# A change to a kernel

A Trainium2 kernel in raw Bass. Each change is traced through the code before it is run; then its result is given, and at the end why.

## The inputs

From the reference program:

~~~python
D_MODEL = 1024
BATCH = 1
SEQ = 256
DEPTH = 1
ATTN_HEADS = 8
HEAD_DIM = D_MODEL // 16
ATTN_WIDTH = ATTN_HEADS * HEAD_DIM
ROPE_DIM = HEAD_DIM // 4
ROPE_THETA = 500000.0
MOBA_BLOCK = 256
MOBA_TOP_K = 3
QUERY_CHUNK = 64
POOL_WINDOWS = (2, 4, 8, 16)
POOL_GROUPS = len(POOL_WINDOWS)
POOL_WIDTH = D_MODEL // 2
POOL_GROUP_DIM = POOL_WIDTH // POOL_GROUPS
N_BRANCHES = 2
IN_WIDTH = 3 * ATTN_WIDTH + POOL_WIDTH + N_BRANCHES * D_MODEL
D_FF = 2816
CONV_WIDTH = 3
EPS = 1e-6
NEG_INF = -1e30
DEPTH_2 = 2
MLA_HEADS = 8
MLA_NOPE = 64
MLA_ROPE = 32
MLA_V = 64
Q_LORA = 384
KV_LORA = 256
ROPE_BASE = 10000.0
DSA_HEADS = 8
DSA_DIM = 64
IDX_HEADS = 8
IDX_DIM = 32
TOPK_MAX = 256
D_MIX = MLA_HEADS * MLA_V + DSA_HEADS * DSA_DIM
N_EXPERTS = 16
N_GROUPS = 4
EXPERTS_PER_GROUP = N_EXPERTS // N_GROUPS
TOP_K_EXPERTS = 2
GROUP_SCORE_K = 2
D_FF_EXPERT = 512
ALPHA = (2.0 * DEPTH_2) ** 0.25
BETA = (8.0 * DEPTH_2) ** -0.25
Q_BLOCK = 128
LN_EPS = 1e-5
RMS_EPS = 1e-6
def setup_inputs(seed=0):
    out = dict(first_inputs(seed))
    for name, value in second_inputs(seed + 1).items():
        if name != "x":
            out[name + "_2"] = value
    return out
def setup_inputs(seed=0):
    import zlib
    import numpy as np
    out = dict(_drawn_inputs(seed))
    spreads = {}
    factors = {'norm_mix_g': 3.395,
     'q_norm_g': 8.0,
     'k_norm_g': 8.0,
     'norm_ffn_g': 2.992,
     'conv_b': 3.099,
     'q_norm_g_2': 8.0,
     'kv_norm_g_2': 8.0,
     'router_bias_2': 4.12}
    for name, (base, spread) in spreads.items():
        noise = np.random.default_rng([zlib.crc32(name.encode()), seed]).standard_normal(out[name].shape)
        drawn = base * np.exp(spread * noise) if base else spread * noise
        out[name] = __import__('jax').numpy.asarray(drawn.astype(out[name].dtype))
    for name, factor in factors.items():
        out[name] = (out[name] * factor).astype(out[name].dtype)
    return out
~~~

## The kernel

This version passes the check below. Parts that the changes do not touch are left out, as marked.

~~~python
from contextlib import ExitStack
import numpy as np
import concourse.bass as bass
from concourse import mybir
F32 = mybir.dt.float32
F32R = mybir.dt.float32r
BF16 = mybir.dt.bfloat16
ACT = mybir.ActivationFunctionType
ALU = mybir.AluOpType
AX = mybir.AxisListType
P = 128
SEQ, D = 256, 1024
HALVES = SEQ // P
DC = D // P
HEADS, HD = 8, 64
# ... lines 16 to 26 left out
QC, KVC = Q_LORA // P, KV_LORA // P
ROPE2 = KR // 2
MLA_D = HD + KR
IDX_HEADS, IDX_D = 8, 32
# ... lines 31 to 40 left out
EXPERTS, EGROUPS, EPG, TOP_E = 16, 4, 4, 2
# ... lines 42 to 54 left out
RING = 3
SLAB = 2048
FM_BANKS = 4
S_QK, S_VU, S_GATE, S_BA, S_BP, S_OUT = 0, 4, 8, 16, 18, 20
# ... lines 59 to 67 left out
DQ_WIDTH = WIDTH // 2
# ... lines 69 to 92 left out
V_G1 = 0
# ... lines 94 to 132 left out
    for half in range(HALVES):
        q = half * P + np.arange(P)
        at = half * SEQ
# ... lines 136 to 157 left out
    both = np.stack([gain, shift]).astype(np.float32)
# ... lines 159 to 161 left out
class Waits:
    def __init__(self, eng, sems):
        self.eng, self.sems, self.count = eng, sems, {}
    def next(self, name, k=1):
        self.count[name] = self.count.get(name, 0) + k
        self.eng.wait_ge(self.sems[name], self.count[name])
    def skip(self, name, k=1):
        self.count[name] = self.count.get(name, 0) + k
    def upto(self, name, n):
        if n > 0:
            self.eng.wait_ge(self.sems[name], n)
def build(nc, A, out):
    ctx = ExitStack()
    with ctx:
        def sb(name, shape, dt=F32):
            return ctx.enter_context(nc.sbuf_tensor(name, shape, dt))
        S = {name: ctx.enter_context(nc.semaphore(name)) for name in SEMAPHORES}
        bank = [ctx.enter_context(nc.psum_tensor(f"bank{i}", [P, 512], F32)) for i in range(8)]
# ... lines 180 to 188 left out
        xs = sb("xs", [P, DC, 2 * SEQ], F32R)
        raw = sb("raw", [P, RING, SLAB])
# ... lines 191 to 193 left out
        with nc.sbuf_tensor("marks", [P, P + 2], BF16) as marks, \
                nc.sbuf_tensor("picked", [P, HALVES * EXPERTS], BF16) as picked:
            pass
        value = sb("value", [P, HALVES, WIDTH])
        with nc.sbuf_tensor("q_r", [P, SLAB], F32R) as q_r, nc.sbuf_tensor("k_r", [P, SLAB], F32R) as k_r:
# ... lines 199 to 201 left out
        with nc.sbuf_tensor("router_gb", [P, 2, DC, EXPERTS], F32) as router_gb:
# ... lines 203 to 206 left out
        with nc.sbuf_tensor("attention_slot", [P, SLAB], F32) as attention_slot:
            pass
        logit = sb("logit", [P, 2, SEQ])
# ... lines 210 to 219 left out
        with nc.sbuf_tensor("hi", [P, RING, SLAB], F32R) as hi, \
                nc.sbuf_tensor("lo", [P, RING, SLAB], F32R) as lo, \
                nc.sbuf_tensor("act_r", [P, 2 * 2 * 2 * SEQ], F32R) as act_r, \
                nc.sbuf_tensor("gates", [P, 2 * DC, SEQ], F32) as gates:
            pass
        with nc.sbuf_tensor("rings", [P, 2 * RING, SLAB], F32), nc.sbuf_tensor("x_t", [P, DC, SEQ], F32) as x_t:
# ... lines 226 to 233 left out
        with nc.sbuf_tensor("low_x", [P, QC + KVC, 2 * SEQ], F32R) as low_x:
# ... lines 235 to 239 left out
        before, one = marks[:, 0:P], marks[:, P:P + 1]
# ... lines 241 to 260 left out
        T_DQ, T_DK, T_IK, T_IQ = 0, 4, 6, 10
        sparse_t = gates[:, 0:12, :]
# ... lines 263 to 293 left out
        def slab_of(tile, n, k):
            return lambda width: tile[:, n % RING, 0:k * width].rearrange("p (k n) -> p k n", k=k)
# ... lines 296 to 308 left out
        def high(n):
            return q_r[:] if apart_from_ring(n) else hi[:, n % RING, :]
        def low(n):
            return k_r[:] if apart_from_ring(n) else lo[:, n % RING, :]
# ... lines 313 to 318 left out
        def wait_raw(eng, n, j=None, per=0):
            eng.wait_ge(S[f"raw_in{n % RING}"], 16 * count(n // RING + 1, j, per // RING))
# ... lines 321 to 336 left out
        def fm_bank(n, low=False):
            return bank[(0 if low else 8 - FM_BANKS) + n % FM_BANKS]
        TURN_B = (5, 2, 3, 4)
        QUP_BANKS = (4, 2)
# ... lines 341 to 346 stand in the diff
        N_STEPS = 2 * HEADS + 3
        def gate_groups_by(step):
            beside = (N_GATE - GATES_ALONE) * GATE_GROUPS - GROUPS_AHEAD - GROUPS_BEHIND
            return GATES_ALONE * GATE_GROUPS + GROUPS_AHEAD + beside * (step + 1) // N_STEPS
        def heads_of(i, part):
            at = part * SEQ
            if i < 2:
                return xs[:, 2 * i:2 * i + 2, at:at + SEQ], bank[6 + i][:].rearrange("p (c t) -> p c t", c=2)
            at += (i - 2) * P
            return xs[:, 4:8, at:at + P], bank[2 + i][:].rearrange("p (c t) -> p c t", c=4)
# ... lines 357 to 360 left out
        def prob_bias(i, keys):
            return spare[:, (i % 4) * SEQ:(i % 4) * SEQ + keys]
# ... lines 363 to 365 left out
        def _(sp):
            def load(n, src, j=None, per=0):
                k, width = src.shape[1], src.shape[2]
                if j is not None or n >= RING:
                    sp.wait_ge(S["lo_done"], count(n - RING + 1, j, per))
                dst = raw[:, n % RING, 0:k * width].rearrange("p (k n) -> p k n", k=k)
# ... lines 372 to 402 left out
            for layer in range(LAYERS):
# ... lines 404 to 423 left out
                def moe_load(m, src):
# ... lines 425 to 431 left out
                    elif m < ATTENTION_SLOT:
                        sp.wait_ge(S["lo_done"], b + L_O + 2 + m - RAW_SLOT)
# ... lines 434 to 475 left out
        def _(pool):
# ... lines 477 to 486 left out
            def slab_low(n, size=SLAB):
                wait_slab(pool, "lo_done", n - 1)
                wait_slab(pool, "hi_done", n)
# ... lines 490 to 493 left out
                ins.then_inc(S["lo_done"], 1)
            spare4 = spare.rearrange("p (i n) -> p i n", i=4)
            def rotate(x1, x2, tmp, shape):
# ... lines 497 to 500 left out
                nc.gpsimd.tensor_tensor(x1, tmp(0), tmp(1), ALU.subtract).then_inc(S["rope_summed"], 1)
# ... lines 502 to 509 left out
            for layer in range(LAYERS):
# ... lines 511 to 538 left out
                for v in range(4):
                    nc.gpsimd.tensor_copy(stage[:, :, 2 + v, IDX_D * v:IDX_D * (v + 1)],
                                          proj[:, :, AT_IK:AT_IK + IDX_D]).then_inc(S["staged"], 1)
# ... lines 542 to 565 left out
        def _(act):
            w = Waits(act, S)
            split = [0]
            def split_hi(n, j=None, per=0, size=SLAB):
                wait_raw(act, n, j, per)
                wait_slot(act, "slab_used", n, j, per)
                nc.scalar.copy(high(n)[:, 0:size], raw[:, n % RING, 0:size]).then_inc(S["hi_done"], 1)
            def split_quarter(n, i):
# ... lines 574 to 578 left out
                if i == 3:
                    ins.then_inc(S["hi_done"], 1)
                    split[0] += 1
            def splits_to(n):
                while split[0] <= min(n, S_END - 1):
# ... lines 584 to 592 left out
                    split[0] += 1
            def first_params():
                loads = [(rows[V_G1:V_BG, :], A["norm_mix_g"][0].rearrange("(c p) -> c p", p=P)),
# ... lines 596 to 619 left out
                    nc.scalar.activation(scratch(i), src, ACT.Square, accum_out=stat[:, 0, i:i + 1])\
                        .then_inc(S["squares_summed"], 1)
            def centred_squares(i):
                w.next("ln_mean_step", 2)
# ... lines 624 to 630 stand in the diff
                    src = fm_bank(fm[0], low)[:, 0:k * SEQ].rearrange("p (c t) -> p c t", c=k)
                    if gain is None:
                        nc.scalar.copy(to[:, b:b + k, 0:SEQ], src).then_inc(S["fm_hi"], 1)
                    else:
                        for c in range(k):
# ... lines 636 to 641 stand in the diff
                def exps(i):
                    act.wait_ge(S["logits"], base + i + 1)
                    w.upto("flipped", base + i - 1)
                    keys = P * (i // HEADS + 1)
                    nc.scalar.activation(prob[:, i % 2, 0:keys], logit[:, i % 2, 0:keys], ACT.Exp,
                                         bias=row_min[:, i:i + 1], scale=-1.0,
                                         accum_out=row_sum[:, i:i + 1]).then_inc(S["probs"], 1)
                def turned(i):
                    act.wait_ge(S["flipped"], base + i + 1)
                    w.upto("weighted", base + i - 1)
                    nk = i // HEADS + 1
                    nc.scalar.copy(prob_t[:, i % 2, 0:nk, :],
# ... lines 654 to 663 left out
            def save_half(n, name, saves):
                wait_slab(act, "slab_used", n)
                for dst, src in saves:
                    nc.scalar.copy(dst, src).then_inc(S[name], 1)
            first_params()
            squares([x[:, i, :] for i in range(HALVES)], lambda i: xn[:, i, :],
                    after=lambda i: act.wait_ge(S[f"x_in{i}"], 16))
# ... lines 671 to 682 stand in the diff
            save_half(S_QK + 3, "qk_saved0", [(qk[:, 0, 512 * i:512 * (i + 1)], bank[i][:]) for i in range(2)])
            splits_to(S_VU + 2)
            table_params()
            splits_to(S_VU + 5)
            save_half(S_VU + 3, "vu_saved0", [(vu[:, 0, 512 * i:512 * (i + 1)], bank[4 + i][:]) for i in range(2)])
            w.next("turned_params")
            nc.scalar.copy(conv[:].rearrange("p t c -> p (t c)"), bank[3][:, 0:(TAPS + 1) * 2 * FFC])\
# ... lines 690 to 704 left out
            for i in range(2):
                nc.scalar.copy(pooled[:, 2 * i:2 * i + 2, :],
# ... lines 707 to 710 left out
            for b in range(2):
                w.next("pairs_turned")
                nc.scalar.copy(q_t[:, 2 * b:2 * b + 2, :], bank[6 + b][:].rearrange("p (c t) -> p c t", c=2))\
# ... lines 714 to 725 left out
            for g in range(GROUPS):
                nc.scalar.activation(xs[:, 4 + g, 0:SEQ], bank[6 + g // 2][:, (g % 2) * SEQ:(g % 2 + 1) * SEQ],
                                     ACT.Copy, scale=vec[:, V_PS + g:V_PS + g + 1]).then_inc(S["mixed_hi"], 1)
# ... lines 729 to 734 left out
            for i in range(4):
                w.next("ab_summed")
                nc.scalar.copy(xs[:, 2 * i:2 * i + 2, 0:SEQ], mix[:, 2 * i:2 * i + 2, :]).then_inc(S["mixed_hi"], 1)
# ... lines 738 to 746 left out
            def ffn_step(n, par, j, jj=None):
                first = jj is None
                split_hi(n + 2, jj, 6)
                for side in (0, 1):
# ... lines 751 to 753 left out
                    for c in range(2):
                        at = j * 2 + side * FFC + c
                        nc.scalar.activation(y[:, side, c, :], bank[side][:, c * SEQ:(c + 1) * SEQ], ACT.Identity,
                                             bias=conv[:, TAPS, bass.ds(at, 1)],
                                             scale=conv[:, 2, bass.ds(at, 1)]).then_inc(S["tap2"], 1)
# ... lines 759 to 762 left out
                if not first:
                    split_hi(n + 4, jj, 6)
                act.wait_ge(S["act_ready"], j + 1)
                nc.scalar.copy(act_s[:, par, :, 0:SEQ], y[:, 1, :, :]).then_inc(S["act_hi"], 1)
# ... lines 767 to 770 left out
            split[0] = S_BLOCK2 + 1
            splits_to(S_BLOCK2 + L_IN + 1)
            earlier = None
            for layer in range(LAYERS):
                b = layer_base(layer)
                feature_major(DC)
# ... lines 777 to 791 left out
                def turned_b(at):
                    act.wait_ge(S["turned_b"], 4 * layer + at + 1)
                    nc.scalar.copy(sparse_t[:, 2 * TURN_B[at]:2 * TURN_B[at] + 2, :],
                                   bank[6][:].rearrange("p (c t) -> p c t", c=2)).then_inc(S["copied_even"], 1)
# ... lines 796 to 804 stand in the diff
                                bank[QUP_BANKS[i]][:, 0:4 * MLA_D].rearrange("p (h d) -> p h d", h=4))])
                feature_major(QC + KVC, lambda c: V_QA + QC * layer + c if c < QC else V_KVA + KVC * layer + c - QC,
                              low=True, to=low_x)
                w.next("gain_sums")
                nc.scalar.copy(route[:, 4, :], bank[6][:, sums_at]).then_inc(S["copied_even"], 1)
# ... lines 810 to 815 left out
                for i in range(N_IDX):
                    idx_relu(i)
# ... lines 818 to 821 left out
                    if i + 1 == IDX_AFTER_UK:
                        save_half(b + L_UK, "kv_saved0",
                                  [(k_up[:, 0, :, 0:HD], bank[0][:].rearrange("p (h d) -> p h d", h=HEADS))])
                    if i + 1 == IDX_AFTER_UV:
                        save_half(b + L_UV, "kv_saved0", [(value[:, 0, :], bank[4][:])])
                for i in range(4):
                    w.next("turned_a")
                    nc.scalar.copy(q_t[:, 2 * i:2 * i + 2, :], q_turned(i)[:].rearrange("p (c t) -> p c t", c=2))\
                        .then_inc(S["copied_q"], 1)
                    w.skip("turned_a")
                def sparse_queries(i):
                    wait_slab(act, "slab_used", b + L_DQ + i)
                    nc.scalar.copy(sparse_t[:, T_DQ + 2 * i:T_DQ + 2 * i + 2, :],
# ... lines 835 to 844 left out
                def heads_high(i):
                    act.wait_ge(S["heads_turned"], 4 * layer + i + 1)
                    dst, src = heads_of(i, 0)
                    nc.scalar.copy(dst, src).then_inc(S["heads_high"], 1)
# ... lines 849 to 863 left out
                def turned_even(half, c):
                    act.wait_ge(S["x_turned"], 8 * layer + 4 * half + 2 * c + 1)
                    dst, src = turned_rows(half, 2 * c)
                    nc.scalar.copy(dst, src).then_inc(S["x_turned_even"], 1)
# ... lines 868 to 873 left out
                def rows_high(half):
                    act.wait_ge(S["rstd_ready"], ROOTS_EARLIER + ROOTS_PER_LAYER * layer + 2 + half)
                    w.next("ln_centred", 2)
                    for i in range(2):
                        nc.scalar.activation(row_chunks(0, half, i), x_chunks(half, i), ACT.Copy,
                                             scale=stat[:, 2, half:half + 1]).then_inc(S["rows_hi"], 1)
# ... lines 880 to 893 left out
                nc.scalar.activation(route[:, 0, :], route[:, 5, :], ACT.Exp, scale=-1.0).then_inc(S["router_exp"], 1)
# ... lines 895 to 897 left out
                def with_gains(dst, src, chunk):
                    gain, shift = (columns[:, layer, 1, g, chunk:chunk + 1] for g in range(2))
# ... lines 900 to 945 left out
                def late_expert(e, t):
# ... lines 947 to 957 left out
                    nc.scalar.activation(late_out[:, 0, :], bank[2][:], ACT.Copy, scale=slot_gate[:, 0:1])\
# ... lines 959 to 965 left out
        def _(dve):
            w = Waits(dve, S)
            split = [0]
            tt = nc.vector.tensor_tensor
            def split_lo(n, j=None, per=0, size=SLAB):
                wait_slab(dve, "hi_done", n, j, per)
                tt(low(n)[:, 0:size], raw[:, n % RING, 0:size], high(n)[:, 0:size].bitcast(F32),
                   ALU.subtract).then_inc(S["lo_done"], 1)
            def splits_to(n):
                while split[0] <= min(n, S_END - 1):
                    m = split[0]
# ... lines 977 to 984 left out
                    split[0] += 1
            def mean_square(parts, eps, signals):
                if signals:
                    w.next("squares_summed", signals)
                for i, (at, k, n) in enumerate(parts):
                    ins = nc.vector.tensor_scalar(stat[:, 1, at:at + k], stat[:, 0, at:at + k], 1.0 / n, eps,
                                                  ALU.mult, ALU.add)
# ... lines 992 to 998 stand in the diff
                    src = fm_bank(fm[0], low)[:, 0:k * SEQ].rearrange("p (c t) -> p c t", c=k)
                    if gain is None:
                        tt(to[:, b:b + k, SEQ:2 * SEQ], src, to[:, b:b + k, 0:SEQ].bitcast(F32), ALU.subtract)\
                            .then_inc(S["fm_lo"], 1)
                    else:
                        for c in range(k):
                            ins = nc.vector.scalar_tensor_tensor(
                                out=to[:, b + c, SEQ:2 * SEQ], in0=src[:, c, :],
                                scalar=vec[:, gain(b + c):gain(b + c) + 1],
# ... lines 1008 to 1013 stand in the diff
                    tt(tmp(dst), a, t, ALU.mult).then_inc(S["rope_products"], 1)
                w.next("rope_products", 4)
                tt(x1, tmp(0), tmp(1), ALU.subtract).then_inc(S["rope_summed"], 1)
                tt(x2, tmp(2), tmp(3), ALU.add).then_inc(S["rope_summed"], 1)
            units = [0]
            def attention(scale, col, sparse=False, before=None, after=None, at_end=None, save_later=False):
                base = units[0]
                def logits(i):
                    half, h = divmod(i, HEADS)
                    keys = P * (half + 1)
                    m = mask[:, half, 0:keys]
                    if sparse:
                        m = prob_bias(i, keys)
                        w.upto("logits", base + i - 3)
                        nc.vector.scalar_tensor_tensor(out=m, in0=dist[:, half, 0:keys],
                                                       scalar=SLOPES[h] / scale, in1=sel_score[:, half, 0:keys],
# ... lines 1030 to 1032 left out
                    w.upto("probs", base + i - 1)
                    nc.vector.tensor_tensor_reduce(logit[:, i % 2, 0:keys], bank[i % 2][:, 0:keys], m, -scale, 3e38,
                                                   ALU.add, ALU.min, row_min[:, i:i + 1]).then_inc(S["logits"], 1)
                def save(half):
# ... lines 1037 to 1041 left out
                    tt(xn[:, half, col:col + WIDTH].rearrange("p (h d) -> p h d", h=HEADS),
# ... lines 1043 to 1063 left out
            def router():
# ... lines 1065 to 1079 left out
                tt(route_pairs[1], other, own, ALU.is_equal).then_inc(S["compared"], 1)
                tt(route_pairs[0], other, own, ALU.is_gt).then_inc(S["compared"], 1)
# ... lines 1082 to 1085 left out
                tt(sums[:, :, 4:6], v[:, :, 0:EPG:2], v[:, :, 1:EPG:2], ALU.add).then_inc(S["vector_step"], 1)
# ... lines 1087 to 1107 left out
            def counted_place():
# ... lines 1109 to 1114 left out
                tt(place, route[:, 4, :], bank[3][:, 0:HALVES * EXPERTS], ALU.add).then_inc(S["vector_step"], 1)
# ... lines 1116 to 1158 left out
            def experts(layer, earlier):
# ... lines 1160 to 1175 left out
                def gated(e):
# ... lines 1177 to 1179 left out
                    tt(act_out(act_e), by_slab(bank[e % 2][SLOTS:P, :]), by_slab(silu_e), ALU.mult).then_inc(S["moe_act_gated"], 1)
# ... lines 1181 to 1202 left out
                for f in (1, 3):
                    moe_wait(dve, layer, "moe_gathered", f + 1)
                    for c in range(2):
                        gain, shift = (columns[:, layer, 1, g, 2 * f + c:2 * f + c + 1] for g in range(2))
# ... lines 1207 to 1228 left out
                def late_expert(e, t):
# ... lines 1230 to 1233 left out
                    for half in range(HALVES):
                        own = place[:, bass.ds(e + EXPERTS * half, 1)].broadcast_to([P, SLOTS])
                        tt(one_hot[:, 0, half, 0, :], iota, own, ALU.is_equal).then_inc(S["late_own"], 1)
                    dve.wait_ge(S["late_own"], t * (2 * HALVES) + 2 * HALVES)
                    for half in range(HALVES):
                        share = route[:, 0, bass.ds(e + EXPERTS * half, 1)].unsqueeze(1).broadcast_to([P, 2, SLOTS])
                        tt(hot_gate[:, 0, half, :].rearrange("p (v s) -> p v s", v=2),
# ... lines 1241 to 1243 left out
                    tt(act_out(act_e), by_slab(bank[1][SLOTS:P, :]), by_slab(silu_e), ALU.mult).then_inc(S["late_gated"], 1)
# ... lines 1245 to 1251 left out
                split[0] += 1
# ... lines 1253 to 1256 left out
            for i in range(HALVES):
                w.next("rstd_ready")
                nc.vector.tensor_scalar(xn[:, i, :], x[:, i, :], stat[:, 2, i:i + 1], None, ALU.mult)\
# ... lines 1260 to 1271 stand in the diff
            w.next("qk_saved1", 2)
            qk_heads = qk.rearrange("p a (h d) -> p (a h) d", d=HD)
            sq = xn[:].rearrange("p a (h d) -> p (a h) d", d=HD)
            n_rows = HALVES * 2 * HEADS
            tt(sq, qk_heads, qk_heads, ALU.mult).then_inc(S["qk_summed"], 1)
# ... lines 1277 to 1283 left out
            tt(qk_heads, qk_heads, stat[:, 2, 0:n_rows].unsqueeze(2).broadcast_to([P, n_rows, HD]), ALU.mult)\
# ... lines 1285 to 1288 left out
            for i in range(2):
# ... lines 1290 to 1292 left out
                gain = head_gain[:, i, :].unsqueeze(1).unsqueeze(1).broadcast_to([P, HALVES, HEADS, HD])
                tt(part, part, gain, ALU.mult).then_inc(S["qk_summed"], 1)
# ... lines 1295 to 1306 left out
            for b in range(2):
                dve.wait_ge(S["pairs_turned"], 3 + b)
                src = bank[4 + b][:].rearrange("p (c t) -> p c t", c=2)
                for odd in range(2):
                    part = slice(HD * odd, HD * (odd + 1))
                    first = 4 * b + odd
                    nc.vector.tensor_copy(k_t[part, first:first + 3:2, :], src[part]).then_inc(S["keys_copied"], 1)
# ... lines 1314 to 1321 left out
            for g in range(GROUPS):
                nc.vector.scalar_tensor_tensor(
                    out=xs[:, 4 + g, SEQ:2 * SEQ], in0=bank[6 + g // 2][:, (g % 2) * SEQ:(g % 2 + 1) * SEQ],
                    scalar=vec[:, V_PS + g:V_PS + g + 1], in1=xs[:, 4 + g, 0:SEQ].bitcast(F32),
                    op0=ALU.mult, op1=ALU.subtract).then_inc(S["mixed_lo"], 1)
# ... lines 1327 to 1332 left out
            def mixed_low(i):
                w.next("mixed_hi")
                tt(xs[:, 2 * i:2 * i + 2, SEQ:2 * SEQ], mix[:, 2 * i:2 * i + 2, :],
                   xs[:, 2 * i:2 * i + 2, 0:SEQ].bitcast(F32), ALU.subtract).then_inc(S["mixed_lo"], 1)
            w.next("gated", 4)
            for i in range(4):
# ... lines 1339 to 1347 left out
                tt(mix[:, 2 * i:2 * i + 2, :], mix[:, 2 * i:2 * i + 2, :], part, ALU.add).then_inc(S["ab_summed"], 1)
            mixed_low(3)
            splits_to(S_FFN)
            def add_to_x(first, half, last):
                for i in range(2):
# ... lines 1353 to 1357 left out
                    tt(part, part, bank[first + 2 * half + i][:], ALU.add).then_inc(S["x_updated"], 1)
# ... lines 1359 to 1375 left out
            def ffn_step(n, par, j, jj=None):
                first = jj is None
# ... lines 1378 to 1396 left out
                tt(y[:, 1, :, :], y[:, 0, :, :], y[:, 1, :, :], ALU.mult).then_inc(S["act_ready"], 1)
# ... lines 1398 to 1406 left out
            split[0] = S_BLOCK2 + 1
# ... lines 1408 to 1411 left out
            for layer in range(LAYERS):
                b = layer_base(layer)
                feature_major(DC)
# ... lines 1415 to 1430 left out
                def turned_b(at):
                    dve.wait_ge(S["turned_b"], 4 * layer + at + 1)
                    nc.vector.tensor_copy(sparse_t[:, 2 * TURN_B[at]:2 * TURN_B[at] + 2, :],
                                          bank[7][:].rearrange("p (c t) -> p c t", c=2)).then_inc(S["copied_odd"], 1)
                score = sel_score
                def idx_add(i):
                    half, h = divmod(i, IDX_HEADS)
                    keys = P * (half + 1)
                    dst = score[:, half, 0:keys]
# ... lines 1440 to 1449 stand in the diff
                    save_half(b + L_QUP + i, "qup_saved1",
                              [(q_up[:, 1, 4 * i:4 * i + 4, 0:MLA_D],
                                bank[QUP_BANKS[i] + 1][:, 0:4 * MLA_D].rearrange("p (h d) -> p h d", h=4))])
                feature_major(QC + KVC, lambda c: V_QA + QC * layer + c if c < QC else V_KVA + KVC * layer + c - QC,
                              low=True, to=low_x)
# ... lines 1455 to 1461 left out
                def causal(half):
                    dst = score[:, half, 0:P * (half + 1)]
                    tt(dst, dst, mask[:, half, 0:P * (half + 1)], ALU.add).then_inc(S["idx_masked"], 1)
                for i in range(N_IDX):
# ... lines 1466 to 1470 left out
                    if i + 1 == IDX_AFTER_UK:
                        save_half(b + L_UK, "kv_saved1",
                                  [(k_up[:, 1, :, 0:HD], bank[1][:].rearrange("p (h d) -> p h d", h=HEADS))])
                    if i + 1 == IDX_AFTER_UV:
                        save_half(b + L_UV, "kv_saved1", [(value[:, 1, :], bank[5][:])])
# ... lines 1476 to 1493 left out
                def selection():
                    w.next("vector_step")
                    for half in range(HALVES):
                        keys = P * (half + 1)
# ... lines 1498 to 1500 left out
                    for half in range(HALVES):
                        keys = P * (half + 1)
# ... lines 1503 to 1507 left out
                def heads_low(i):
                    w.next("heads_high")
                    dst, src = heads_of(i, 1)
                    tt(dst, src, heads_of(i, 0)[0].bitcast(F32), ALU.subtract).then_inc(S["heads_low"], 1)
# ... lines 1512 to 1536 left out
                def variance(half):
# ... lines 1538 to 1540 left out
                    apart, rest = stat[:, 1, 10 + half:11 + half], stat[:, 1, 12 + half:13 + half]
# ... lines 1542 to 1629 left out
                if layer + 1 < LAYERS:
                    wait_slab(dve, "lo_done", b + PER_LAYER)
        @block.tensor
        def _(pe):
            w = Waits(pe, S)
            mm = nc.tensor.matmul
# ... lines 1636 to 1646 left out
            def feature_major(chunks, src, ahead=DC, low=False):
                first = fm[0]
                turned = [ahead]
                for b in range(0, min(chunks, ahead), 2):
                    turn_pair(b, chunks, src, low)
                def chunk_there(c):
                    if c % 2 == 0:
                        if c + ahead == turned[0] < chunks:
                            turn_pair(turned[0], chunks, src, low)
                            turned[0] += 2
                        w.upto("fm_lo", first + c // 2 + 1)
                return chunk_there
            def fm_ready():
                w.upto("fm_lo", fm[0])
# ... lines 1661 to 1671 left out
            def feature_major_by_half(src, there):
                first = fm[0]
                w.upto("fm_lo", first)
                for half in range(HALVES):
                    for c in range(DC):
                        there(half, c)
                        at = (c % 2) * SEQ + half * P
                        ins = turn(fm_bank(first + c // 2)[:, at:at + P], src(c, half))
# ... lines 1680 to 1682 left out
                def chunk_there(c):
                    if c % 2 == 0:
                        w.upto("fm_lo", first + c // 2 + 1)
                return chunk_there
            def products(out_, lhs_hi, lhs_lo, rhs_hi, rhs_lo, first, last):
                mm(out_, lhs_hi, rhs_hi, start=first, stop=False)
# ... lines 1689 to 1695 stand in the diff
                    first, last = open_ and kk == 0, close and kk == slabs * k_per - 1
                    at = half * P
                    a_hi = lhs[:, chunk + kk, at:at + P]
                    a_lo = lhs[:, chunk + kk, SEQ + at:SEQ + at + P]
                    for i, width in enumerate(widths):
                        if columns not in (None, i):
                            continue
                        c0 = sum(widths[:i])
                        ins = products(banks[half][i][:, 0:width], a_hi, a_lo, wh[:, k, c0:c0 + width],
                                       wl[:, k, c0:c0 + width], first, last)
# ... lines 1706 to 1712 stand in the diff
                            ins = chunk_products(s, k, half)
                            if k == k_per - 1 and half == HALVES - 1:
                                ins.then_inc(S["slab_used"], 1)
                            if between:
                                between()
                if apart:
                    last = [(s, k) for s in range(slabs - apart, slabs) for k in range(k_per)]
                    for s, k in last:
                        if k == 0:
                            wait_slab(pe, "lo_done", n + s, j, per)
                        if ready:
                            ready(chunk + s * k_per + k)
                        ins = chunk_products(s, k, 0)
                    ins.then_inc(S["half_out"], 1)
                    for s, k in last:
                        ins = chunk_products(s, k, 1, columns=0)
                    ins.then_inc(S["left_out"], 1)
                    for s, k in last:
                        ins = chunk_products(s, k, 1, columns=1)
                        if k == k_per - 1:
                            ins.then_inc(S["slab_used"], 1)
            def feature_slab(n, k_chunks, columns, banks, chunk=0, j=None, per=0, ready=None):
                wait_slab(pe, "lo_done", n, j, per)
                wh, wl = (slab_of(t, n, k_chunks)(columns) for t in (hi, lo))
                for c in range(columns // P):
                    dst = banks[c // 2][:, (c % 2) * SEQ:(c % 2 + 1) * SEQ]
                    for k in range(k_chunks):
                        if ready and c == 0:
                            ready(chunk + k)
                        x_hi, x_lo = xs[:, chunk + k, 0:SEQ], xs[:, chunk + k, SEQ:2 * SEQ]
                        col = slice(c * P, (c + 1) * P)
                        mm(dst, wh[:, k, col], x_hi, start=k == 0, stop=False)
                        mm(dst, wh[:, k, col], x_lo, start=False, stop=False)
# ... lines 1746 to 1748 left out
            def attention(q, k, v, beside=None):
                base, n = units[0], 2 * HEADS
                def score(i):
# ... lines 1752 to 1754 left out
                    keys = P * (half + 1)
# ... lines 1756 to 1764 left out
                def weigh(i):
                    half, h = divmod(i, HEADS)
                    pe.wait_ge(S["probs_turned"], base + i + 1)
                    for c in range(half + 1):
                        ins = mm(bank[4 + half][:, h * HD:(h + 1) * HD], prob_t[:, i % 2, c, :], v(h, c),
# ... lines 1770 to 1781 left out
            halves4 = [[bank[0], bank[1]], [bank[2], bank[3]]]
            acc = [[bank[4], bank[5]], [bank[6], bank[7]]]
            def busy(n, to):
                for _ in range(n):
                    mm(to[:], zeros[:], zeros[:, 0:1].broadcast_to([P, 512]), start=True, stop=True)
            def open_acc():
                for half in range(HALVES):
                    for i in range(2):
                        mm(acc[half][i][:], zeros[:], zeros[:, 0:1].broadcast_to([P, 512]), start=True, stop=False)
            pe.wait_ge(S["fills_set"], 2)
            busy(14, bank[1])
            w.next("first_in", 16 * N_FIRST)
# ... lines 1794 to 1800 stand in the diff
            pe.wait_ge(S["conv_in"], 16 * N_CONV)
            for t in range(TAPS + 1):
                ins = turn(bank[3][:, t * 2 * FFC:(t + 1) * 2 * FFC], conv_rows[:, t, :])
            ins.then_inc(S["turned_params"], 1)
# ... lines 1805 to 1808 left out
            for g in range(GROUPS):
                dst = bank[4 + g // 2][:, (g % 2) * SEQ:(g % 2 + 1) * SEQ]
                for half in range(HALVES):
                    ins = mm(dst, vu[:, half, WIDTH + g * P:WIDTH + (g + 1) * P], band[:, g, half, :],
# ... lines 1813 to 1817 left out
            for b in range(4):
                for c in range(2):
                    for half in range(HALVES):
                        at = c * SEQ + half * P
                        col = (2 * b + c) * P
                        ins = turn(bank[(6, 7, 4, 5)[b]][:, at:at + P], qk[:, half, col:col + P])
# ... lines 1824 to 1826 left out
            def gates_to(n):
                while gate_group[0] < n:
                    i, part = divmod(gate_group[0], GATE_GROUPS)
                    c, k = divmod(part, DC)
                    if part == 0:
                        wait_slab(pe, "lo_done", S_GATE + i)
                        if i >= GATES_ALONE + 2:
                            pe.wait_ge(S["gates_saved"], 2 * (i - 1))
                    wh, wl = (slab_of(t, S_GATE + i, DC)(256)[:, k, c * P:(c + 1) * P] for t in (hi, lo))
# ... lines 1836 to 1854 left out
            fm_chunk = feature_major(4, lambda c, half: xn[:, half, c * P:(c + 1) * P], ahead=4)
# ... lines 1856 to 1871 left out
            fm_chunk = feature_major_by_half(lambda c, half: xn[:, half, c * P:(c + 1) * P], normed_columns)
            pe.wait_ge(S["fills_set"], 4)
            def down(n, par, j, jj=None, last=False):
                pe.wait_ge(S["act_lo"], j)
                token_major(n, 1, 2, [512, 512], acc, lhs=act_s[:, par], j=jj, per=6, open_=False, close=last,
                            apart=int(last))
# ... lines 1878 to 1891 left out
            for layer in range(LAYERS):
                b = layer_base(layer)
                if layer:
                    fm_chunk = feature_major_by_half(lambda c, half: x[:, half, c * P:(c + 1) * P],
                                                     by_columns(HALVES * (layer - 1)))
                else:
                    w.next("x_updated", 8)
                    fm_chunk = feature_major(DC, lambda c, half: x[:, half, c * P:(c + 1) * P], ahead=4)
                token_major(b + L_IN, 2, IN_CHUNKS[0], [IN_WIDTH] * 2, halves4, ready=fm_chunk, close=False)
                token_major(b + L_IN + 2, 1, IN_CHUNKS[2], [IN_WIDTH] * 2, halves4, chunk=DC - IN_CHUNKS[2], ready=fm_chunk,
                            open_=False)
                token_major(b + L_IN_B, 2, DC // 2, [IN_B_WIDTH], [[bank[6]], [bank[7]]])
                w.next("normed", 2 * HALVES)
                fm_chunk = feature_major(QC + KVC, lambda c, half: xn[:, half, c * P:(c + 1) * P], ahead=4, low=True)
                def sparse_src(c, half):
                    if c < T_IQ:
                        return stage[:, half, c - T_DK, :]
                    return proj[:, half, AT_IQ + (c - T_IQ) * P:AT_IQ + (c - T_IQ + 1) * P]
                def turn_b(at):
                    w.upto(("copied_even", "copied_odd")[at % 2], (5 * layer + 1, 2 * layer)[at % 2] + at // 2)
                    for c in range(2):
                        for half in range(HALVES):
                            col = c * SEQ + half * P
                            ins = turn(bank[6 + at % 2][:, col:col + P], sparse_src(2 * TURN_B[at] + c, half))
# ... lines 1916 to 1923 left out
                def idx_score():
                    i = scored[0]
                    scored[0] += 1
                    if i == 0:
                        w.next("copied_even", 3)
# ... lines 1929 to 1937 stand in the diff
                w.next("pads_zero", 2)
                for k in range(DC):
                    ins = mm(bank[6][:, sums_at].rearrange("p (g e) -> p g e", g=2), const[:, C_ONE:C_ONE + 1].broadcast_to([P, P]),
                             router_gb[:, :, k, :], start=k == 0, stop=k == DC - 1)
                ins.then_inc(S["gain_sums"], 1)
                qup = [[[bank[QUP_BANKS[i] + half]] for half in range(HALVES)] for i in range(2)]
                token_major(b + L_QUP, 1, QC, [4 * MLA_D], qup[0], lhs=low_x, ready=fm_chunk, between=qup_first)
# ... lines 1945 to 1947 left out
                token_major(b + L_QUP + 1, 1, QC, [4 * MLA_D], qup[1], lhs=low_x, between=idx_score)
                token_major(b + L_UK, 1, KVC, [WIDTH], [[bank[0]], [bank[1]]], chunk=QC, lhs=low_x, between=idx_score)
                w.next("qup_saved0")
                w.next("qup_saved1")
                token_major(b + L_UV, 1, KVC, [WIDTH], [[bank[4]], [bank[5]]], chunk=QC, lhs=low_x, between=idx_score)
                while scored[0] < N_IDX:
                    idx_score()
                for name in ("qup_saved0", "qup_saved1", "kv_saved0", "kv_saved1"):
# ... lines 1956 to 1964 stand in the diff
                        asked[0] += 1
                        n = b + L_DQ + s
                        if at == 0:
                            wait_slab(pe, "lo_done", n)
                        wh, wl = (slab_of(t, n, DC)(DQ_WIDTH)[:, k, c * P:(c + 1) * P] for t in (hi, lo))
                        ins = products(bank[6 + s][:, c * SEQ:(c + 1) * SEQ], wh, wl, xs[:, k, 0:SEQ], xs[:, k, SEQ:2 * SEQ],
                                       k == 0, k == DC - 1)
                        if at == 2 * DC - 1:
                            ins.then_inc(S["slab_used"], 1)
                for i in range(4):
                    for src, to, copied in ((q_up, q_turned(i), "copied_q"), (k_up, k_turned(i), "copied_k")):
                        w.upto(copied, 4 * layer + i - 1 if i else 0)
                        for c in range(2):
                            for half in range(HALVES):
                                at = c * SEQ + half * P
                                ins = turn(to[:, at:at + P], src[:, half, 2 * i + c, :])
                        ins.then_inc(S["turned_a"], 1)
                    sparse_queries(GROUPS_BY_TURN[i])
                w.next("kv_saved0")
                w.next("kv_saved1")
# ... lines 1985 to 1997 left out
                def router_products(half, c):
                    for k in range(4 * c, 4 * c + 4):
                        if k % 2 == 0:
                            w.next("x_turned_odd" if k % 4 else "x_turned_even")
                        ins = mm(bank[6 + half][:, 0:EXPERTS], x_t[:, k, half * P:(half + 1) * P],
# ... lines 2003 to 2005 left out
                def out_groups(half, first, end):
                    for g in range(first, end):
# ... lines 2008 to 2018 left out
                        if half == 0 and g % 4 == 0:
                            wait_slab(pe, "lo_done", n)
# ... lines 2021 to 2024 left out
                        wh, wl = (t.rearrange("p (k n) -> p k n", k=2)[:, k, 512 * i:512 * (i + 1)] for t in (high(n), low(n)))
# ... lines 2026 to 2034 left out
                def turn_heads(i):
                    for at, (c, half) in enumerate([(2 * i + c, half) for c in range(2) for half in range(HALVES)] if i < 2
                                                   else [(4 + c, i - 2) for c in range(4)]):
                        to = bank[6 + i if i < 2 else 2 + i]
# ... lines 2039 to 2076 left out
                first, second = (picked[:, EXPERTS * half:EXPERTS * (half + 1)] for half in range(HALVES))
# ... lines 2078 to 2260 left out
~~~

## The check

Each version is built for the chip and then run in the instruction-level simulator with its race detector on. The run must end, and the outputs must be finite and agree with the reference within bounds. A version can fail by a data race, a semaphore race, a deadlock, NaN or inf, wrong values, a read of memory that it has not written, or a refusal by the build. The simulator fills memory that was never written with NaN and refuses most reads of bytes that still belong to an earlier tile. The race detector takes semaphore waits and drains, with what follows from them, as order. Queue order serves between TensorE's matmuls and transposes, except in the row-tile case below; on another engine it does not order a compute instruction's write after an earlier compute instruction's read, whatever the distance. It also counts as data races, when nothing orders them, two engines on one PSUM bank and 32-partition quadrant, reads included; two matmuls from different row tiles of one tiling mode into one bank and quadrant; and two Pool instructions in which different Q7 cores both read or both write the same 16 partitions, the cores being counted from each operand's start partition. A wait on an engine's compute instruction covers its earlier compute instructions. Most reads of SBUF or PSUM bytes last written under another tensor's name are refused, padding included.

## Change 1, to the kernel above

~~~diff
--- before.py
+++ after.py
@@ -341,6 +341,10 @@
         IDX_AFTER_QUP, IDX_AFTER_UK, IDX_AFTER_UV = 6, 10, 14
         N_IDX = HALVES * IDX_HEADS
         GROUPS_BY_TURN = (0, 0, 3, 6)
+        IDX_RING = 4
+        def idx_at(i, keys):
+            col = (i % IDX_RING // 2) * SEQ
+            return bank[6 + i % 2][:, col:col + keys]
         N_GATE, GATE_GROUPS = 8, 2 * DC
         GATES_ALONE = 2
         GROUPS_AHEAD, GROUPS_BEHIND, GROUPS_LAST = 10, 10, 6
@@ -624,7 +628,7 @@
                 nc.scalar.activation(flat[:, i * D:(i + 1) * D], x[:, i, :], ACT.Square, bias=stat[:, 1, 2 + i:3 + i],
                                      accum_out=stat[:, 0, 4 + i:5 + i]).then_inc(S["squares_summed"], 1)
             fm = [0]
-            def feature_major(chunks, gain=None, low=False, to=xs):
+            def feature_major(chunks, gain=None, low=False, to=xs, after_first=None):
                 for b in range(0, chunks, 2):
                     k = min(2, chunks - b)
                     w.next("fm_turned")
@@ -636,6 +640,8 @@
                             nc.scalar.activation(to[:, b + c, 0:SEQ], src[:, c, :], ACT.Copy,
                                                  scale=vec[:, gain(b + c):gain(b + c) + 1]).then_inc(S["fm_hi"], 1)
                     fm[0] += 1
+                    if b == 0 and after_first:
+                        after_first()
             units = [0]
             def attention(after=None):
                 base = units[0]
@@ -671,12 +677,13 @@
             w.next("turned_params")
             nc.scalar.copy(vec[:], bank[0][:, 0:V_N]).then_inc(S["params_copied"], 1)
             w.next("params_copied")
-            wait_raw(act, S_QK)
             first = slice(0, SLAB // 2), slice(SLAB // 2, SLAB)
-            for part, name in zip(first, ("first_high", "hi_done")):
-                nc.scalar.copy(high(S_QK)[:, part], raw[:, S_QK, part]).then_inc(S[name], 1)
-            split[0] += 1
-            feature_major(DC, lambda c: V_G1 + c)
+            def first_slab():
+                wait_raw(act, S_QK)
+                for part, name in zip(first, ("first_high", "hi_done")):
+                    nc.scalar.copy(high(S_QK)[:, part], raw[:, S_QK, part]).then_inc(S[name], 1)
+                split[0] += 1
+            feature_major(DC, lambda c: V_G1 + c, after_first=first_slab)
             splits_to(S_QK + 2)
             gain_params()
             splits_to(S_QK + 5)
@@ -796,9 +803,8 @@
                 def idx_relu(i):
                     keys = P * (i // IDX_HEADS + 1)
                     act.wait_ge(S["idx_scores"], N_IDX * layer + i + 1)
-                    w.upto("idx_added", N_IDX * layer + i - 1)
-                    nc.scalar.activation(logit[:, i % 2, 0:keys], bank[6 + i % 2][:, 0:keys], ACT.Relu,
-                                         scale=IDX_D ** -0.5).then_inc(S["idx_relu"], 1)
+                    at = idx_at(i, keys)
+                    nc.scalar.activation(at, at, ACT.Relu, scale=IDX_D ** -0.5).then_inc(S["idx_relu"], 1)
                 def save_qup(i):
                     save_half(b + L_QUP + i, "qup_saved0",
                               [(q_up[:, 0, 4 * i:4 * i + 4, 0:MLA_D],
@@ -992,7 +998,7 @@
                     if i == len(parts) - 1:
                         ins.then_inc(S["mean_square"], 1)
             fm = [0]
-            def feature_major(chunks, gain=None, low=False, to=xs):
+            def feature_major(chunks, gain=None, low=False, to=xs, after_first=None):
                 for b in range(0, chunks, 2):
                     k = min(2, chunks - b)
                     w.next("fm_hi", 1 if gain is None else k)
@@ -1008,6 +1014,8 @@
                                 in1=to[:, b + c, 0:SEQ].bitcast(F32), op0=ALU.mult, op1=ALU.subtract)
                         ins.then_inc(S["fm_lo"], 1)
                     fm[0] += 1
+                    if b == 0 and after_first:
+                        after_first()
             def rotate(x1, x2, c, s, tmp, shape, step="rope"):
                 c, s = (t.unsqueeze(2).broadcast_to(shape) for t in (c, s))
                 for dst, a, t in ((0, x1, c), (1, x2, s), (2, x2, c), (3, x1, s)):
@@ -1260,12 +1268,13 @@
                     .then_inc(S["normed"], 1)
             w.next("params_copied")
             first = slice(0, SLAB // 2), slice(SLAB // 2, SLAB)
-            for part, name in zip(first, ("first_high", "hi_done")):
-                dve.wait_ge(S[name], 1)
-                ins = tt(low(S_QK)[:, part], raw[:, S_QK, part], high(S_QK)[:, part].bitcast(F32), ALU.subtract)
-            ins.then_inc(S["lo_done"], 1)
-            split[0] += 1
-            feature_major(DC, lambda c: V_G1 + c)
+            def first_slab():
+                for part, high_there, low_there in zip(first, ("first_high", "hi_done"), ("first_high", "lo_done")):
+                    dve.wait_ge(S[high_there], 1)
+                    tt(low(S_QK)[:, part], raw[:, S_QK, part], high(S_QK)[:, part].bitcast(F32), ALU.subtract)\
+                        .then_inc(S[low_there], 1)
+                split[0] += 1
+            feature_major(DC, lambda c: V_G1 + c, after_first=first_slab)
             splits_to(S_QK + 5)
             save_half(S_QK + 3, "qk_saved1", [(qk[:, 1, 512 * i:512 * (i + 1)], bank[2 + i][:]) for i in range(2)])
             w.next("qk_saved0", 2)
@@ -1440,10 +1449,10 @@
                     w.next("idx_relu")
                     weight = idx_w[:, half, h:h + 1]
                     if h == 0:
-                        nc.vector.tensor_scalar(dst, logit[:, i % 2, 0:keys], weight, None, ALU.mult)\
+                        nc.vector.tensor_scalar(dst, idx_at(i, keys), weight, None, ALU.mult)\
                             .then_inc(S["idx_added"], 1)
                     else:
-                        nc.vector.scalar_tensor_tensor(out=dst, in0=logit[:, i % 2, 0:keys], scalar=weight, in1=dst,
+                        nc.vector.scalar_tensor_tensor(out=dst, in0=idx_at(i, keys), scalar=weight, in1=dst,
                                                        op0=ALU.mult, op1=ALU.add).then_inc(S["idx_added"], 1)
                     w.next("idx_added")
                 def save_qup(i):
@@ -1689,7 +1698,7 @@
                 mm(out_, lhs_lo, rhs_hi, start=False, stop=False)
                 return mm(out_, lhs_hi, rhs_lo, start=False, stop=last)
             def token_major(n, slabs, k_per, widths, banks, chunk=0, lhs=xs, j=None, per=0, open_=True, close=True,
-                            ready=None, between=None, apart=0):
+                            ready=None, between=None, apart=0, k_from=0):
                 def chunk_products(s, k, half, columns=None):
                     kk = s * k_per + k
                     wh, wl = (slab_of(t, n + s, k_per)(sum(widths)) for t in (hi, lo))
@@ -1706,7 +1715,7 @@
                     return ins
                 for s in range(slabs - apart):
                     wait_slab(pe, "lo_done", n + s, j, per)
-                    for k in range(k_per):
+                    for k in range(0 if s else k_from, k_per):
                         if ready:
                             ready(chunk + s * k_per + k)
                         for half in range(HALVES):
@@ -1794,7 +1803,17 @@
             turn(bank[0][:, 0:V_N], rows).then_inc(S["turned_params"], 1)
             busy(3, bank[1])
             fm_chunk = feature_major_by_half(lambda c, half: xn[:, half, c * P:(c + 1) * P], normed_half)
-            token_major(S_QK, 4, 2, [512, 512], halves4, ready=fm_chunk)
+            wh, wl = (slab_of(t, S_QK, 2)(1024) for t in (hi, lo))
+            places = [(half, i) for half in range(HALVES) for i in range(2)]
+            pe.wait_ge(S["first_high"], 1)
+            fm_chunk(0)
+            for half, i in places:
+                for at in (half * P, SEQ + half * P):
+                    mm(halves4[half][i][:], xs[:, 0, at:at + P], wh[:, 0, 512 * i:512 * (i + 1)], start=at < SEQ, stop=False)
+            pe.wait_ge(S["first_high"], 2)
+            for half, i in places:
+                mm(halves4[half][i][:], xs[:, 0, half * P:half * P + P], wl[:, 0, 512 * i:512 * (i + 1)], start=False, stop=False)
+            token_major(S_QK, 4, 2, [512, 512], halves4, ready=fm_chunk, open_=False, k_from=1)
             token_major(S_VU, 4, 2, [512, 512], acc)
             w.next("qk_saved0", 2)
             w.next("qk_saved1", 2)
@@ -1929,9 +1948,9 @@
                         w.next("copied_odd", 2)
                     half, h = divmod(i, IDX_HEADS)
                     keys = P * (half + 1)
-                    if i >= 2:
-                        pe.wait_ge(S["idx_relu"], N_IDX * layer + i - 1)
-                    mm(bank[6 + i % 2][:, 0:keys], sparse_t[:, T_IQ + h // 4, half * P:(half + 1) * P],
+                    if i >= IDX_RING:
+                        pe.wait_ge(S["idx_added"], N_IDX * layer + i + 1 - IDX_RING)
+                    mm(idx_at(i, keys), sparse_t[:, T_IQ + h // 4, half * P:(half + 1) * P],
                        sparse_t[:, T_IK + h % 4, 0:keys], start=True, stop=True).then_inc(S["idx_scores"], 1)
                 w.next("in_saved0", 3)
                 w.next("in_saved1", 3)
@@ -1956,9 +1975,10 @@
                     w.next(name)
                 pe.wait_ge(S["rope_summed"], 2 + 4 * (layer + 1))
                 w.next("kr_spread")
-                w.next("idx_relu", N_IDX)
                 asked = [0]
                 def sparse_queries(groups_by):
+                    if groups_by and not asked[0]:
+                        w.upto("idx_added", N_IDX * (layer + 1))
                     while asked[0] < groups_by:
                         s, at = divmod(asked[0], 2 * DC)
                         c, k = divmod(at, DC)
~~~

### Trace

1. The hunks, in order:
 - Helpers: `IDX_RING = 4` and `idx_at(i, keys)`, which gives `bank[6 + i % 2]` at column `(i % 4 // 2) * 256`.
 - ACT `feature_major`: parameter `after_first`, called once after pair 0.
 - ACT startup: the split of slab S_QK moves into `first_slab`, run after pair 0 (`raw`, `hi`, `first_high`, `hi_done`).
 - ACT `idx_relu`: writes in place in PSUM instead of into `logit`; its wait on `idx_added` goes.
 - DVE `feature_major` and `first_slab`: same move; `low` halves increment `first_high`, then `lo_done`.
 - DVE `idx_add`: reads `idx_at` in PSUM instead of `logit`.
 - PE `token_major`: `k_from`, which skips leading chunks of the first slab.
 - PE startup: chunk 0 of S_QK is written by hand into banks 0 to 3.
 - PE `idx_score`: the wait on `idx_relu` from i = 2 becomes a wait on `idx_added` from i = 4.
 - PE `sparse_queries`: `w.next("idx_relu", N_IDX)` is replaced by a wait on `idx_added` for all 16.

2. Startup split, counts. ACT: pair 0 waits `fm_turned`, increments `fm_hi` twice, then the raw wait, `first_high` to 1, `hi_done` to 1. DVE: `w.next("fm_hi", 2)`, `fm_lo` to 1, then waits `first_high` 1, increments `first_high` to 2, waits `hi_done` 1, increments `lo_done` to 1. PE: transposes, `first_high` 1, `fm_chunk(0)` on `fm_lo` 1, `first_high` 2, then `lo_done` 1 inside `token_major`. Is there a cycle? PE issues the transposes before any of these waits, and ACT pair 0 needs only those, so each wait has a producer that does not depend on it. No cycle.

3. Can different increments meet one wait on `first_high`? The value 1 comes only from ACT, because the DVE increment is issued after DVE's own wait for 1. The value 2 needs both. The increments are ordered, so no wait is ambiguous.

4. Coverage of the hand-written products. `SLAB // 2` = 1024 is exactly chunk k = 0 at width 1024. For half 0, `at` is 0 then 256; for half 1, 128 then 384. `start=at < SEQ` is true once per bank, for the high part. Each of banks 0 to 3 gets hi·hi, lo·hi and hi·lo, the same three as `products`. With `k_from=1` and `open_=False`, chunk 1 uses start False, and slabs 1 to 3 start at k = 0 because of `0 if s else k_from`. Nothing is missing or doubled, and each bank is opened once, as the Trainium skill's PSUM page asks of an accumulation group.

5. Does bank 0 still hold parameters being copied to `vec`? ACT waits `params_copied` before pair 0, DVE waits on `fm_hi`, and PE waits `fm_lo` 1 through `fm_chunk(0)`. That chain closes it. The feature-major banks are 4 to 7 (`8 - FM_BANKS`), apart from 0 to 3. xs chunk 0, both parts, is complete at `fm_lo` 1.

6. Operand legality of the index path. `nc.scalar.activation(at, at, ACT.Relu, ...)` reads and writes F32 PSUM, legal for ScalarE. DVE reads one PSUM tensor with `dst` in SBUF, so at most one PSUM tensor input. 256 columns plus offset 256 ends at 512, within the bank. All legal.

7. Ring by hand. i = 0: bank 6, columns 0. i = 1: bank 7, columns 0. i = 2: bank 6, columns 256. i = 3: bank 7, columns 256. i = 4: bank 6, columns 0 again. Bytes of one slot are reused after `idx_added` reaches i - 3, so for i = 4 after add 0. By bytes the reuse is safe. The four slots, however, lie in only two banks.

8. Is PE on bank 6 kept apart from ACT on bank 6? Score 2 writes bank 6, columns 256 on. The new wait is under `if i >= IDX_RING`, so i = 2 has none. The old wait for i = 2 was `idx_relu` 1, that is, relu 0 finished. Relu 0 now waits only for `idx_scores` 1 and then reads and writes bank 6, columns 0 on. The order that is missing runs from relu 0 to matmul 2.

9. Could other PE waits supply it? The calls come through `between`, which runs after each (k, half): `token_major(b + L_QUP + 1, 1, QC, ...)` with QC = 3 makes 6 calls, scores 0 to 5, matching `IDX_AFTER_QUP` = 6. Within that call the only `wait_slab` is before the k loop, and there is no `ready`. The products between scores wait for nothing. `copied_even` and `copied_odd` are waited for at i = 0 and concern earlier copies. `qup_first` has its body left out, but the constants 6, 10, 14 fit a ring that starts in the second slab. Nothing printed orders relu 0 before matmul 2.

10. A middle trip. Score 4 waits `idx_added` 1, which covers relu 0 and add 0 only. Relu 2 sits in bank 6, columns 256 on, and waits only for `idx_scores` 3, already given. Matmul 4 into bank 6 and relu 2 in bank 6 are unordered. In general matmul i against relu i - 2: PE knows only add i - 4. The last trip repeats it: `while scored[0] < N_IDX` issues scores 14 and 15 back to back, 15 waiting `idx_added` 12 while relu 13 in bank 7 is free to run.

11. ACT against DVE. Relu 2 waits only `idx_scores`, since `w.upto("idx_added", ...)` was removed. Add 0 reads `idx_at(0)` in bank 6 after `idx_relu` 1. Add 0 and relu 2 share bank 6 with nothing between them. Before the change add 0 read `logit` in SBUF, so this pair is new. PE against DVE is likewise open: matmul 4 waits for add 0, but matmul 6 waits only for add 2, leaving add 4 in bank 6 free of it.

12. Do disjoint columns save these? The Trainium skill's PSUM page says two different engines on one bank and 32-partition quadrant collide even at disjoint columns, reads included, and asks for guarding by bank and quadrant. All accesses here span 128 partitions, so every quadrant is shared. The check counts this as a data race.

13. The tail. `sparse_queries` waits `idx_added` 16 per layer before its first product, which covers every relu and add on banks 6 and 7. The first call has `groups_by` 0 and skips the wait; the banks of `q_turned` and `k_turned` are left out, so nothing is claimed about them.

14. Weighing. The startup rearrangement holds: no cycle, right chunk coverage, bank 0 ordered. The index ring has byte-safe slots but drops bank-level order on every step from i = 2 on, between PE and ACT and between ACT and DVE. The first pair is matmul 2 against relu 0 in bank 6, in layer 0, and the missing order does not depend on timing. The forecast is a data race through a PSUM bank conflict.

Verdict before the run: it fails with a data race (chance of passing: 4 in 100).

### Result

The version failed with a data race.

~~~text
PsumBankConflict: PSUM bank conflict (core 0): Activation READ(bank6) and the earlier PE WRITE(bank6) both use PSUM bank 6, partitions 0-31, and nothing orders them: the earlier instruction is PE instruction #2566 and engine Activation is only synchronized with PE instructions through #2558.
Prior Instruction I-6613 :  PE Matmult out=[dt.float32@bank6_set+256:[[512, 128], [1, 128]]] in=[dt.float32@gates_set+2048:[[4096, 128], [1, 128]], dt.float32@gates_set+2560:[[4096, 128], [1, 128]]] start_tensor_calc=True stop_tensor_calc=True tile_size=(128, 128) tile_position=(0, 0)  update:S[idx_scores]++1
Current Instruction I-1481 : ACT Activation wait:S[idx_scores]>=1 out=[dt.float32@bank6_set:[[512, 128], [1, 128]]] in=[dt.float32@bank6_set:[[512, 128], [1, 128]], 0, 0.1767766952966369, 0] func=ActivationFunctionType.Relu  update:S[idx_relu]++1
~~~

## Trying a fix

Step 8 found it: PE instruction #2566, output `bank6_set+256`, is score 2; Activation is relu 0, synchronized with PE only through #2558. Four slots over banks 6 and 7 must become one per bank, each reused after its add. The other banks serve neighbouring products.

~~~diff
--- before.py
+++ after.py
@@ -342,5 +342,5 @@
         N_IDX = HALVES * IDX_HEADS
         GROUPS_BY_TURN = (0, 0, 3, 6)
-        IDX_RING = 4
+        IDX_RING = 2
         def idx_at(i, keys):
             col = (i % IDX_RING // 2) * SEQ
~~~

With `IDX_RING = 2` every column offset is 0 and score i waits for add i - 2, the last user of its bank, so relu and add of either bank stay clear of PE and of each other. This wait is tighter than the one on relu i - 2 in the passing kernel. The saves after 6, 10 and 14 adds need slabs released earlier, so they form no cycle; left-out splits on DVE or the turned banks might still hide one fault. Chance of passing: 85 in 100.

The patched version passed the check.

The run confirms that one score per bank, reused after its add, removes the conflict; the version was not run on a chip. This cures the fault and gives up two of the four slots. "The other banks serve neighbouring products" is too broad: no printed product writes banks 2 and 3 during the `L_UV` product, so they are free once the saves of `qup[1]` have read them. The printed `w.next("qup_saved0")` and `w.next("qup_saved1")` before that product count only the saves of `qup[0]`, from banks 4 and 5; the second pair of waits comes after the last score. Scores in banks 2 and 3 would therefore need waits of their own. Pairing both scores of a bank, with waits per pair, would be another place to mend.

## Why change 1 failed

The rule comes from the Trainium skill's PSUM page and the check: two engines on one bank and quadrant must be ordered, disjoint columns or not. Before the change, `pe.wait_ge(S["idx_relu"], N_IDX * layer + i - 1)` from i = 2 kept PE behind the relu, and the add read `logit` in SBUF. A chip would be harmed if the accesses overlap: the page gives `PSUM_COLLISION` and mostly wrong read data for such pairs. That is not run for this kernel.

The trace in hindsight. Step 8 decided it, with step 12 supplying the bank rule. Step 9 used `qup_first`, whose body is left out, only as a fit to the constants 6, 10, 14; the message confirms that nothing orders the pair. The further pairs of steps 10 and 11 (relu 2 against matmul 4, add 0 against relu 2, add 4 against matmul 6) were not reported. The printed waits leave them open, though parts of the ACT and DVE loops and of the slab waits are left out (a `wait_slab` stands before matmul 6). The patched version orders each of them: matmul i follows add i - 2, and relu i follows matmul i. The startup rearrangement of steps 2 to 5 stays unchanged in the patched version, which passed the check.

To carry over. When a PSUM buffer shared by several engines is deepened by splitting banks into column slots, check the waits by bank and quadrant, not by slot alone: a reuse distance of four slots in two banks leaves neighbours two steps apart unordered.
